# A change to a kernel

A Trainium2 kernel in Tile. Each change is traced through the code before it is run; then its result is given, and at the end why.

## The inputs

From the reference program:

~~~python
D_MODEL = 1024
BATCH = 1
SEQ = 256
DEPTH = 2
ATTN_HEADS = 16
HEAD_DIM = 64
ATTN_WIDTH = ATTN_HEADS * HEAD_DIM
IDX_HEADS = 8
IDX_DIM = 64
IDX_SCALE = (IDX_HEADS ** -0.5) * (IDX_DIM ** -0.5)
TOPK_MAX = 256
Q_BLOCK = 128
ROPE_THETA = 10000.0
D_INNER = 2 * D_MODEL
SSM_HEAD_DIM = 64
SSM_HEADS = D_INNER // SSM_HEAD_DIM
SSM_GROUPS = 4
HEADS_PER_GROUP = SSM_HEADS // SSM_GROUPS
D_STATE = 128
SSM_CONV = 4
SSM_CHUNK = 256
XBC_WIDTH = D_INNER + 2 * SSM_GROUPS * D_STATE
D_FF = 2816
FFN_CONV = 3
EPS = 1e-6
SPLITS = (ATTN_WIDTH, ATTN_WIDTH, ATTN_WIDTH, IDX_HEADS * IDX_DIM, IDX_DIM, IDX_HEADS,
          D_INNER, XBC_WIDTH, SSM_HEADS, D_MODEL, D_MODEL)
IN_WIDTH = sum(SPLITS)
SPLIT_POINTS = tuple(int(v) for v in np.cumsum(SPLITS)[:-1])
MLA_HEADS = 8
MLA_NOPE = 64
MLA_ROPE = 32
MLA_QK = MLA_NOPE + MLA_ROPE
MLA_V = 64
MLA_Q_RANK = 384
MLA_KV_RANK = 256
ROPE_BASE = 10000.0
GLA_HEADS = 4
GLA_DK = 64
GLA_DV = 128
GLA_GATE_RANK = 16
GLA_TAU = 16.0
def setup_inputs(seed=0):
    out = dict(first_inputs(seed))
    for name, value in second_inputs(seed + 1).items():
        if name != "x":
            out[name + "_2"] = value
    return out
def setup_inputs(seed=0):
    import zlib
    import numpy as np
    out = dict(_drawn_inputs(seed))
    spreads = {}
    factors = {'q_norm_g': 6.884,
     'k_norm_g': 6.712,
     'ssm_conv_b': 8.0,
     'd_skip': 3.078,
     'ffn_conv_b': 8.0,
     'norm1_g_2': 3.066,
     'mla_q_norm_g_2': 8.0,
     'mla_kv_norm_g_2': 8.0,
     'mla_q_head_g_2': 8.0,
     'mla_k_head_g_2': 8.0,
     'gla_b_gate_2': 3.114,
     'gla_out_g_2': 6.472,
     's5_lam_re_2': 64.0,
     's5_lam_im_2': 24.192,
     's5_b_re_2': 33.864,
     's5_b_im_2': 34.128,
     's5_c_re_2': 34.016,
     's5_c_im_2': 34.672,
     's5_log_dt_2': 25.488,
     's5_b_glu_2': 62.724,
     'gate_b_2': 8.0,
     'norm2_g_2': 4.225}
    for name, (base, spread) in spreads.items():
        noise = np.random.default_rng([zlib.crc32(name.encode()), seed]).standard_normal(out[name].shape)
        drawn = base * np.exp(spread * noise) if base else spread * noise
        out[name] = __import__('jax').numpy.asarray(drawn.astype(out[name].dtype))
    for name, factor in factors.items():
        out[name] = (out[name] * factor).astype(out[name].dtype)
    return out
~~~

## The kernel

This version passes the check below. Parts that the changes do not touch are left out, as marked.

~~~python
import math
from contextlib import ExitStack
import numpy as np
import concourse.bass as bass
import concourse.tile as tile
from concourse import mybir
from concourse._compat import with_exitstack
import concourse._compat as _compat
def _quiet(msg, *args, **kwargs):
    pass
_compat.warn_once_per_call_stack = _quiet
_compat.log.warn_once_per_call_stack = _quiet
F32 = mybir.dt.float32
F32R = mybir.dt.float32r
I32 = mybir.dt.int32
AF = mybir.ActivationFunctionType
OP = mybir.AluOpType
AX = mybir.AxisListType
EPS = 1e-6
RSQRT_BITS = 0x5F3759DF
T = 256
D = 1024
NEG = -3.0e38
SENT = -3.3e38
SPLIT_AT = -3.15e38
IDX_SCALE = (8 ** -0.5) * (64 ** -0.5)
TWO_PI = 2.0 * math.pi
MAGIC = 12582912.0
# ... lines 29 to 31 left out
PI_SAFE = 3.1415925
LOG1P = tuple(2.0 * x for x in (1.0, 0.33333158493, 0.20012426376, 0.13980713487, 0.14087332785))
SP = 1024
C_Q, C_K, C_V, C_IQ, C_IK, C_IW, C_Z, C_XBC, C_DT, C_GA, C_GM = (
    0, 1024, 2048, 3072, 3584, 3648, 3656, 5704, 8776, 8808, 9832)
E_CQ, E_CKV, E_KPE, E_GQ, E_GK, E_GV, E_GLR, E_GR, E_SU, E_GATE = (
    0, 384, 640, 672, 928, 1184, 1696, 1712, 2224, 2736)
def _slabs_t(name, l, col, kts, m=128):
    return [(name, l, kt * 128, col, m) for kt in kts]
ATTN_O = ((0, 0, 0, 1), (0, 1, 0, 1), (0, 1, 0, 1), (0, 0, 0, 1), (2, 0, 0, 0))
EARLY = (0, 4)
ADA_A = (range(16, 40), range(20, 40))
ADA_X = ((), ())
ADA_O = (range(40, 48), range(40, 48))
ADA_UP = range(8, 16)
ADA_O1 = range(8)
O_FREE = 32
ADA_DOWN = range(16, 20)
def weight_plan():
    plan = []
    def ada(l, cols):
        return [("ada", l, c) for c in cols]
    def mixed(slabs, extra):
        out, done = [], 0
        for i, s in enumerate(slabs):
            out.append(s)
            upto = len(extra) * (i + 1) // len(slabs)
            out += extra[done:upto]
            done = upto
        return out
# ... lines 62 to 146 left out
    out, stream, pos, col, parts = [], [], None, SP, 0
# ... lines 148 to 160 left out
def _cols(a):
    a = np.asarray(a).reshape(-1, 128)
    return np.ascontiguousarray(a.T)
def small_params(inp):
    items = []
    def add(key, a):
        items.append((key, a))
    for l in range(2):
# ... lines 169 to 179 left out
        add(("dtb", l), _cols(np.tile(np.asarray(inp["dt_bias"][l]), 4)))
        add(("alog", l), _cols(np.tile(np.asarray(inp["a_log"][l]), 4)))
# ... lines 182 to 190 left out
    at, n = {}, 0
    for key, a in items:
        at[key] = (n, a.shape[1])
        n += a.shape[1]
    return at, np.ascontiguousarray(np.concatenate([a for _, a in items], axis=1))
# ... lines 196 to 212 left out
    at, n = {}, 0
    for k, a in items.items():
        at[k] = (n, a.shape[1])
        n += a.shape[1]
    return at, np.ascontiguousarray(np.concatenate(list(items.values()), axis=1).astype(np.float32))
# ... lines 218 to 220 left out
    plan = weight_plan()
    places, stream = place(plan)
# ... lines 223 to 229 left out
    for s, at in zip(plan, places):
# ... lines 231 to 260 left out
class HL:
    def __init__(self, hi, lo, per=4):
        self.h, self.l, self.per = hi, lo, per
    def hi(self, k):
        return self.h[k // self.per][:, k % self.per, :]
    def lo(self, k):
        return self.l[k // self.per][:, k % self.per, :]
@with_exitstack
def program(ctx: ExitStack, tc: tile.TileContext, a, out, pp_at, cst_at):
    nc = tc.nc
    V, S, G, PE, SY = nc.vector, nc.scalar, nc.gpsimd, nc.tensor, nc.sync
    cpool = ctx.enter_context(tc.tile_pool(name="cpool", bufs=1))
    wpool = ctx.enter_context(tc.tile_pool(name="wpool", bufs=1))
    slots = ctx.enter_context(tc.tile_pool(name="slots", bufs=1))
    tmp = ctx.enter_context(tc.tile_pool(name="tmp", bufs=1))
    ps_mm = ctx.enter_context(tc.tile_pool(name="psmm", bufs=1, space=bass.MemoryType.PSUM))
    ps_x = ctx.enter_context(tc.tile_pool(name="psx", bufs=1, space=bass.MemoryType.PSUM))
    dram = ctx.enter_context(tc.tile_pool(name="dram", bufs=1, space=bass.MemoryType.DRAM))
    NSLOT = 21
    NFILL = 4
    PUP = 4
    PDN = 2
    LATE = 6
# ... lines 284 to 286 left out
    NTH = 2
    NSC = 2
    LAG = 2
    SHARE = {"w_ff2_2": 3, "w_ff1_2": 4, "w_ssm_o": 4, "w_out_2": 3}
    ADA_POOL = (3, 6, 9)
    CHAIN = 2
    SQ_PAIRS = (3, 3, 3, 3)
    SQ_ENG = G
    FF1_X = (4, 5)
    UP_X = (2,3)
    NORM_AT = (0, 3)
    cst = cpool.tile([128, a["cst"].shape[1]], F32, name="cst")
    pp = cpool.tile([128, a["pp"].shape[1]], F32, name="pp")
    ones = cpool.tile([128, 128], F32, name="ones")
    eps = cpool.tile([128, 1], F32, name="eps")
    hpi = cpool.tile([128, 1], F32, name="hpi")
    cact = slots.tile([128, 4, 256], F32, name="cact", tag="s4", bufs=NSLOT).rearrange("p a b -> p (a b)")
    S.dma_start(cact, bass.AP(tensor=a["c"].tensor, offset=a["c"].offset, ap=[[0, 128], [1, 1024]]))
    xns = [slots.tile([128, 4, 256], F32, name="xn", tag="s4", bufs=NSLOT) for _ in range(2)]
    xns = [x.rearrange("p a b -> p (a b)") for x in xns]
    for t in range(2):
        S.dma_start(xns[t], a["x"][t * 128:(t + 1) * 128])
    S.dma_start(cst, a["cst"])
    S.dma_start(pp, a["pp"])
    V.memset(ones, 1.0)
    V.memset(eps, EPS)
    V.memset(hpi, math.pi / 2)
    def C(key):
        o, n = cst_at[key]
        return cst[:, o:o + n]
    def P(key, j=None):
        o, n = pp_at[key]
        return pp[:, o:o + n] if j is None else pp[:, o + j:o + j + 1]
    ident = C("ident")
    def slot(dt=F32, name="s4"):
        return slots.tile([128, 4, 256], dt, name=name, tag="s4", bufs=NSLOT)
    def fill(name):
        return slots.tile([128, 4, 256], F32, name=name, tag="fill", bufs=NFILL)
    def t256(name="t256", dt=F32):
        return tmp.tile([128, 256], dt, name=name, tag="t256", bufs=N256)
    def t512(name="t512", dt=F32):
        return tmp.tile([128, 512], dt, name=name, tag="t512", bufs=N512)
    def t384(name):
        return tmp.tile([128, 384], F32, name=name, tag="t384", bufs=N384)
    def tiny(n, name="tiny"):
        return tmp.tile([128, n], F32, name=name, tag=f"tiny{n}", bufs={24: 1, 16: 4, 64: 1}.get(n, 8))
    def pmm():
        return ps_mm.tile([128, 512], F32, name="pmm", tag="pmm", bufs=4)
    def px():
        return ps_x.tile([128, 512], F32, name="px", tag="px", bufs=4)
    plan = weight_plan()
    places, stream = place(plan)
    AHEAD = 3
    NRAW = 5
    NHI = 4
    NLO = 3
    PRIO = 1500
    split = {}
    st = {"at": 0, "made": 0}
    until = {}
    wpos = [i for i, x in enumerate(stream) if x[0] == "w"]
    for k, i in enumerate(wpos):
        until[i] = wpos[k + AHEAD] if k + AHEAD < len(wpos) else len(stream) - 1
    first_use = {}
    for s, at in zip(plan, places):
        if at is not None:
            first_use.setdefault(at[0], s[0])
    def make(i):
        raw = wpool.tile([128, SP], F32, name="raw", tag="raw", bufs=NRAW)
        what = stream[i]
        with tc.high_priority(offset=PRIO):
            if what[0] == "w":
                st["load"] = SY.dma_start(raw, a["w"][what[1]]).ins
                hi = wpool.tile([128, SP], F32R, name="whi", tag="whi", bufs=NHI)
                lo = wpool.tile([128, SP], F32R, name="wlo", tag="wlo", bufs=NLO)
                S.activation(hi, raw, AF.Copy)
                name = first_use[i]
                eng = V if name in SHARE and what[1] % SHARE[name] == 0 else G
                eng.tensor_tensor(lo, raw, hi, OP.subtract)
                split[i] = (hi, lo)
            else:
                ada_part(raw, what[1], what[2])
    def need_ada(l, cols):
        for i, x in enumerate(stream):
            if x[0] == "ada" and x[1] == l and x[2] in cols:
                while st["made"] <= i:
                    make(st["made"])
                    st["made"] += 1
    def weight(n, name):
        while plan[st["at"]][0] == "ada":
            st["at"] += 1
        i = st["at"]
        assert plan[i][0] == name and plan[i][4] == n, (plan[i], name, n)
        pos, col = places[i]
        st["at"] += 1
        while st["made"] <= min(until[pos], len(stream) - 1):
            make(st["made"])
            st["made"] += 1
        hi, lo = split[pos]
        st["last"] = (pos, col, n)
        return hi[:, col:col + n], lo[:, col:col + n]
    def lin_t(name, src, kts, m=128, parts=(128,), n=T, ps=None):
        ps = pmm() if ps is None else ps
        kts = list(kts)
        for q, kt in enumerate(kts):
            if parts == (128,):
                wh, wl = weight(m, name)
            else:
                wh, wl = joined([(weight(c, name), st["last"])[1] for c in parts])
            PE.matmul(ps[:m, :n], wh, src.hi(kt), start=q == 0, stop=False)
            PE.matmul(ps[:m, :n], wh, src.lo(kt), start=False, stop=False)
            PE.matmul(ps[:m, :n], wl, src.hi(kt), start=False, stop=q == len(kts) - 1)
        return ps
    def joined(at):
        pos, col, n = at[0]
        for p, c, m in at[1:]:
            assert p == pos and c == col + n
            n += m
        hi, lo = split[pos]
        return hi[:, col:col + n], lo[:, col:col + n]
    def add_n(ps, src, kt, w, start, stop):
        n = w[0].shape[-1]
        for t in range(2):
            ts = slice(t * 128, t * 128 + 128)
            PE.matmul(ps[t][:, :n], src.hi(kt)[:, ts], w[0], start=start, stop=False)
            PE.matmul(ps[t][:, :n], src.hi(kt)[:, ts], w[1], start=False, stop=False)
            PE.matmul(ps[t][:, :n], src.lo(kt)[:, ts], w[0], start=False, stop=stop)
    def lin_n(name, src, kts, n):
        ps = [pmm(), pmm()]
        kts = list(kts)
        for q, kt in enumerate(kts):
            add_n(ps, src, kt, weight(n, name), q == 0, q == len(kts) - 1)
        return ps
    def evict(ps, dst, ss, at):
        S.activation(dst, ps, AF.Copy)
        sq = t512("sqn")
        S.activation(sq, ps, AF.Square)
        V.tensor_reduce(ss[:, at:at + 8], sq.rearrange("p (h d) -> p h d", d=64), AX.X, OP.add)
    def new_hl(n, name):
        k = (n + 3) // 4
        return HL([slot(F32R, name + "h") for _ in range(k)], [slot(F32R, name + "l") for _ in range(k)])
    def to_hl(dst, k, src, bias=None, scale=None, eng=None):
        if bias is not None:
            S.activation(dst.hi(k), src, AF.Identity, bias=bias)
            V.scalar_tensor_tensor(dst.lo(k), src, bias, dst.hi(k), OP.add, OP.subtract)
        elif scale is not None:
            S.activation(dst.hi(k), src, AF.Copy, scale=scale)
            V.scalar_tensor_tensor(dst.lo(k), src, scale, dst.hi(k), OP.mult, OP.subtract)
        else:
            S.activation(dst.hi(k), src, AF.Copy)
            (eng or V).tensor_tensor(dst.lo(k), src, dst.hi(k), OP.subtract)
    def rsqrt(v, n):
        q, r = tiny(n, "rq"), tiny(n, "rr")
        ri = r.bitcast(I32)
        V.tensor_scalar(ri, v.bitcast(I32), 1, None, OP.logical_shift_right)
        V.tensor_scalar(ri, ri, -1, RSQRT_BITS, OP.mult, OP.add)
        for _ in range(3):
            V.tensor_tensor(q, r, r, OP.mult)
            V.scalar_tensor_tensor(q, q, -0.5, v, OP.mult, OP.mult)
            V.scalar_tensor_tensor(r, q, 1.5, r, OP.add, OP.mult)
        return r
    def mean_eps(ss, n, width, eps_=EPS):
        v = tiny(n, "rv")
        V.tensor_scalar(v, ss, 1.0 / width, eps_, OP.mult, OP.add)
        return v
    def add_squares(ps, sq, first, last, col=0):
        for t in range(2):
            PE.matmul(ps[:, col + t:col + t + 1], sq[:, t * 128:(t + 1) * 128], ones[:, 0:1],
                      start=first and t == 0, stop=last, skip_group_check=True)
    def sumsq(tiles, ps=None, col=0, pairs=0):
        ps = px() if ps is None else ps
# ... lines 458 to 468 left out
    def spread(r, ps, col=0):
        for t in range(2):
            PE.matmul(ps[:, col + t * 128:col + (t + 1) * 128], r[:, t:t + 1].to_broadcast([128, 128]), ident,
                      start=True, stop=True)
        return ps[:, col:col + T]
    X = [slot(name="x"), slot(name="x")]
    def xt(j):
        return X[j // 4][:, j % 4, :]
    class Norm:
        def __init__(self, gcol=None, shift=None, late=0):
            self.ps, self.gcol = px(), gcol
            self.acc = tmp.tile([128, T], F32, name="nacc", tag="nacc", bufs=1)
            self.done, self.late, self.shift = 0, late, shift
            if shift is None:
                self.xg = None if gcol is None else new_hl(8, "xg")
            elif not late:
                self.room()
        def room(self):
            room = [[slot(dt, "xg").rearrange("p a b -> p (a b)")[:, :3 * (T + 2)].rearrange(
                "p (a b) -> p a b", a=3) for dt in (F32R, F32R)] for _ in range(3)]
            self.xg = HL([x for x, _ in room], [x for _, x in room], 3)
            for i, (x, y) in enumerate(room):
                n = min(3, 8 - 3 * i)
                s_ = self.shift[:, 3 * i:3 * i + n, None].to_broadcast([128, n, 2])
                S.activation(x[:, :n, T:], s_, AF.Copy)
                V.tensor_tensor(y[:, :n, T:], s_, x[:, :n, T:], OP.subtract)
        def add(self, j):
            sq = t256("sq") if j else self.acc
            S.activation(sq, xt(j), AF.Square)
            if 0 < j < 7:
                V.tensor_tensor(self.acc, self.acc, sq, OP.add)
            if j >= 6:
                add_squares(self.ps, self.acc if j == 6 else sq, j == 6, j == 7)
            if self.late and j == self.late:
                self.room()
            if self.gcol is not None and j >= self.late:
                for k in range(self.done, j + 1):
                    g = self.gcol[:, k:k + 1]
                    hi = self.xg.hi(k)[:, :T]
                    S.activation(hi, xt(k), AF.Identity, scale=g)
                    V.scalar_tensor_tensor(self.xg.lo(k)[:, :T], xt(k), g, hi, OP.mult, OP.subtract)
                self.done = j + 1
        def close(self):
            self.v = mean_eps(self.ps[:, :2], 2, D)
            self.r = tmp.tile([128, T], F32, name="nr", tag="nr", bufs=1)
            S.activation(self.r, spread(rsqrt(self.v, 2), px()), AF.Copy)
        def tile(self, h, j, gcol, shift=None):
            v = t256("nv")
            V.scalar_tensor_tensor(v, xt(j), gcol[:, j:j + 1], self.r, OP.mult, OP.mult)
            to_hl(h, j, v, None if shift is None else shift[:, j:j + 1])
    def reduce_angle(dst, ang, shape_like):
        n = shape_like("rn")
        V.tensor_scalar(n, ang, 1.0 / TWO_PI, MAGIC, OP.mult, OP.add)
        V.tensor_scalar(n, n, MAGIC, None, OP.subtract)
        V.scalar_tensor_tensor(dst, n, -CW1, ang, OP.mult, OP.add)
        V.scalar_tensor_tensor(dst, n, -CW2, dst, OP.mult, OP.add)
        V.scalar_tensor_tensor(dst, n, -CW3, dst, OP.mult, OP.add)
        V.tensor_scalar(dst, dst, PI_SAFE, -PI_SAFE, OP.min, OP.max)
    def sincos(sn, cs, r, scratch):
        S.activation(sn, r, AF.Sin)
        S.activation(scratch, r, AF.Abs)
        S.activation(cs, scratch, AF.Sin, bias=hpi, scale=-1.0)
    def log1pexp_neg(x, y, mk):
        e, z, z2 = mk("e"), mk("z"), mk("z2")
        S.activation(e, x, AF.Abs)
        S.activation(e, e, AF.Exp, scale=-1.0)
        V.tensor_scalar(z, e, 2.0, None, OP.add)
        V.reciprocal(z, z)
        V.tensor_tensor(z, z, e, OP.mult)
        V.tensor_tensor(z2, z, z, OP.mult)
        V.tensor_scalar(y, z2, LOG1P[4], None, OP.mult)
        for k in (3, 2, 1):
            V.scalar_tensor_tensor(y, y, LOG1P[k], z2, OP.add, OP.mult)
        V.scalar_tensor_tensor(y, y, LOG1P[0], z, OP.add, OP.mult)
    def transpose_to(dst, srcs, m, ncol):
        ps = px()
        for j, s in enumerate(srcs):
            PE.transpose(ps[:m, j * ncol:(j + 1) * ncol], s, ident[:ncol, :ncol])
        S.activation(dst, ps[:m, :len(srcs) * ncol].rearrange("p (j c) -> p j c", c=ncol), AF.Copy)
    cth = slot(name="cth").rearrange("p a b -> p (a b)")
    S.activation(cth, cact, AF.Tanh, scale=0.5)
    V.scalar_tensor_tensor(cact, cth, 1.0, cact, OP.add, OP.mult)
    mods = [cpool.tile([128, 48], F32, name=f"mod{l}") for l in range(2)]
    seg = [cpool.tile([128, 16, 4], F32, name=f"seg{l}") for l in range(2)]
# ... lines 553 to 557 left out
        at = col % 8 * 2 + col // 8
# ... lines 559 to 567 left out
    modb = [cpool.tile([128, 48], F32, name=f"modb{l}") for l in range(2)]
    gmod = [cpool.tile([128, 16], F32, name=f"gmod{l}") for l in range(2)]
    def ada_done(l, cols):
        if cols[0] < 16:
            V.tensor_reduce(mods[l][:, cols[0]:cols[-1] + 1:cols.step], seg[l][:, cols[0]:cols[-1] + 1:cols.step],
                            AX.X, OP.add)
        pick = lambda x: x[:, cols[0]:cols[-1] + 1:cols.step]
        V.tensor_tensor(pick(modb[l]), pick(mods[l]), pick(P(("b_ada", l))), OP.add)
    with tc.high_priority(offset=2 * PRIO):
        for t in range(2):
            xf = xns[t]
            for q in range(2):
                transpose_to(X[q][:, :, t * 128:(t + 1) * 128],
                             [xf[:, (q * 4 + j) * 128:(q * 4 + j + 1) * 128] for j in range(4)], 128, 128)
        norms = [Norm()]
        for j in range(8):
            norms[0].add(j)
    posi = cpool.tile([128, 2], I32, name="posi")
    S.dma_start(posi, a["pos"])
    posf = cpool.tile([128, 2], F32, name="posf")
    V.tensor_copy(posf, posi)
    rcos = cpool.tile([128, 2, 32], F32, name="rcos")
    rsin = cpool.tile([128, 2, 32], F32, name="rsin")
    ang = cpool.tile([128, 2, 32], F32, name="ang")
    for t in range(2):
        V.tensor_scalar(ang[:, t, :], C("inv"), posf[:, t:t + 1], None, OP.mult)
    angr = cpool.tile([128, 2, 32], F32, name="angr")
    reduce_angle(angr, ang, lambda n: tiny(64, n).rearrange("p (a b) -> p a b", a=2))
    sincos(rsin, rcos, angr, ang)
    def load_rows(ofs, n):
        rows = tmp.tile([128, 192], F32, name="rows", tag="rows", bufs=1)
        SY.dma_start(rows[:, :n], bass.AP(tensor=a["rows"].tensor, offset=a["rows"].offset + ofs,
                                          ap=[[0, 128], [1, n]]))
        return rows
    def gain_tables(rows, gofs, cos, sin, half, name):
        tb = tmp.tile([128, 4, 2, 32], F32, name=name, tag="gtab", bufs=2)
        g1 = rows[:, gofs:gofs + half][:, None, :].to_broadcast([128, 2, half])
        g2 = rows[:, gofs + half:gofs + 2 * half][:, None, :].to_broadcast([128, 2, half])
        for i, (c, g) in enumerate(((cos, g1), (sin, g2), (cos, g2), (sin, g1))):
            G.tensor_tensor(tb[:, i, :, :half], c, g, OP.mult)
        return tb
# ... lines 609 to 622 left out
    def attention(heads, qT, kT, scale, bias, vN, out_hl):
        for h0 in heads:
            pr = {}
            for t, hs in ((1, (h0, h0 + 2)), (1, (h0 + 1, h0 + 3)), (0, (h0, h0 + 2)), (0, (h0 + 1, h0 + 3))):
# ... lines 627 to 631 left out
                s = t512("sc") if t else tmp.tile([128, 256], F32, name="sc", tag="sc", bufs=NSC)
# ... lines 633 to 665 left out
    def scale1(l, ks):
        cs = slice(ks[0], ks[-1] + 1)
        ada_done(l, range(ks[0], 16, 8) if len(ks) == 1 else range(16))
        V.scalar_tensor_tensor(gmod[l][:, cs], modb[l][:, 8 + ks[0]:9 + ks[-1]], 1.0, P(("n1", l))[:, cs],
                               OP.add, OP.mult)
    def block1(l):
        nx = norms.pop()
        with tc.high_priority(offset=0 if l else 2 * PRIO):
# ... lines 674 to 679 left out
        for k in range(8):
# ... lines 681 to 683 left out
            elif k < EARLY[l]:
                sc, u = tiny(1, "sc"), t256("upre")
                S.activation(sc, first[k][:, T:T + 1], AF.Copy, scale=0.5)
                V.tensor_tensor(u, first[k][:, :T], nx.r, OP.mult)
                S.activation(ga[k // 4][:, k % 4, :], u, AF.Tanh, bias=sc, scale=0.5)
            nx.tile(h, k, g1, s1)
        rows = load_rows(l * 320, 128)
        wm = [joined([(weight(n, "w_in"), st["last"])[1] for n in (32, 64, 8)]) for _ in range(8)]
        ps, pn = px(), [[pmm(), pmm()] for _ in range(2)]
        for k in range(8):
            PE.matmul(ps[:104, :T], wm[k][0], h.hi(k), start=k == 0, stop=False)
            PE.matmul(ps[:104, :T], wm[k][0], h.lo(k), start=False, stop=False)
            PE.matmul(ps[:104, :T], wm[k][1], h.hi(k), start=False, stop=k == 7)
            for p_ in pn:
                add_n(p_, h, k, weight(512, "w_in"), k == 0, k == 7)
        misc = t256("misc")
        S.activation(misc[:104], ps[:104, :T], AF.Copy)
        mN = tmp.tile([128, 2, 104], F32, name="mN", tag="mN", bufs=1)
# ... lines 702 to 705 left out
        ss = {nm: tiny(32, "ss") for nm in "qk"}
# ... lines 707 to 712 left out
        dtcs = tmp.tile([64, 256], F32, name="dtcs", tag="dtcs", bufs=1)
# ... lines 714 to 728 left out
        dcN = tmp.tile([128, 2, 64], F32, name="dcN", tag="dcN", bufs=1)
        transpose_to(dcN, [dtcs[:, t * 128:(t + 1) * 128] for t in range(2)], 128, 64)
        csd = dram.tile([32, 256], F32, name=f"csd{l}")
# ... lines 732 to 747 left out
        bias = {}
        for t in (1, 0):
# ... lines 750 to 753 left out
            sc = tmp.tile([128, nk], F32, name="bias", tag=f"bias{t}", bufs=1)
# ... lines 755 to 766 left out
            for r in range(8):
                m8 = tiny(8, "m8")
                V.max(m8, sc)
                V.match_replace(sc, m8, sc, SENT)
            V.tensor_scalar(sc, sc, SPLIT_AT, NEG, OP.is_gt, OP.mult)
            V.tensor_tensor(sc, sc, cz, OP.min)
            bias[t] = sc
        TT = {}
        rs = {nm: rsqrt(mean_eps(ss[nm], 32, 64), 32) for nm in "qk"}
        for nm, gofs in (("q", 0), ("k", 64)):
            tb = gain_tables(rows, gofs, rcos, rsin, 32, "tb" + nm)
            TT[nm] = [slot(name=nm + "T"), slot(name=nm + "T")]
            for t in range(2):
                r = rs[nm][:, t * 16:(t + 1) * 16]
# ... lines 781 to 785 left out
                for q in range(2):
                    transpose_to(TT[nm][q][:, :, t * 128:(t + 1) * 128],
                                 [xr[:, (q * 4 + j) * 128:(q * 4 + j + 1) * 128] for j in range(4)], 128, 128)
        qT = lambda hh: TT["q"][hh // 8][64 * (hh % 2):64 * (hh % 2) + 64, (hh // 2) % 4, :]
        kT = lambda hh: TT["k"][hh // 8][64 * (hh % 2):64 * (hh % 2) + 64, (hh // 2) % 4, :]
        def conv(ps, kind, j, taps, dst):
            w = lambda i: P((kind + "w", l, i), j)
            S.activation(dst, ps, AF.Identity, bias=P((kind + "b", l), j), scale=w(taps - 1))
            for s in range(1, taps):
                V.scalar_tensor_tensor(dst[:, s:], ps[:, :T - s], w(taps - 1 - s), dst[:, s:], OP.mult, OP.add)
        def silu2(u):
            th = tmp.tile([128, 256], F32, name="th", tag="th", bufs=NTH)
            S.activation(th, u, AF.Tanh, scale=0.5)
            V.scalar_tensor_tensor(u, th, 1.0, u, OP.add, OP.mult)
# ... lines 800 to 824 left out
        ys = [None] * 4
        att = attention(range(0, 16, 4), qT, kT, 0.125, lambda t: bias[t],
                        lambda t, hh: vN[t][:, hh * 64:hh * 64 + 64], o)
        for n in range(16):
# ... lines 829 to 831 left out
            if j == 0:
                ys[g] = slot(name="xs")
            ps = lin_t("w_in", h, range(8))
            conv(ps[:, :T], "c", n, 4, ys[g][:, j, :])
            silu2(ys[g][:, j, :])
        for _ in att:
            pass
        y = HL([], [])
        def load_cs(g):
            out = []
            for half in range(2):
                csb = slot(name="csb")
                with tc.issue_after(st["load"]):
                    SY.dma_start(csb, bass.AP(tensor=csd.tensor, offset=csd.offset + g * 2048 + half * 1024,
                                              ap=[[0, 128], [256, 4], [1, 256]]))
                out.append(csb)
            return out
        def ssm_head(g):
            xs, xdt = ys[g], [t512("xdtn") for _ in range(2)]
            for t in range(2):
                pt = px()
                for j in range(4):
                    PE.transpose(pt[:, j * 128:(j + 1) * 128], xs[:, j, t * 128:(t + 1) * 128], ident)
                V.tensor_tensor(xdt[t].rearrange("p (h d) -> p h d", d=64), pt.rearrange("p (h d) -> p h d", d=64),
                                dcN[:, t, 32 + 8 * g:40 + 8 * g][:, :, None].to_broadcast([128, 8, 64]), OP.mult)
            return xdt
        def ssm_norm(g):
            xs = ys[g]
            r = rsqrt(mean_eps(sumsq([xs[:, j, :] for j in range(4)], pairs=SQ_PAIRS[g]), 2, 512, 16 * EPS), 2)
            yield
            r = spread(r, px())
            for j in range(4):
                V.scalar_tensor_tensor(xs[:, j, :], xs[:, j, :], P(("sg", l), g * 4 + j), r, OP.mult, OP.mult)
                if j == 0:
                    y.h.append(slot(F32R, "yh"))
                    y.l.append(slot(F32R, "yl"))
                to_hl(y, g * 4 + j, xs[:, j, :])
        def attn_out(n):
            for _ in range(n):
                j = next(outs)
                pa = lin_t("w_attn_o", o, range(8))
                gg = ga[j // 4][:, j % 4, :]
                V.scalar_tensor_tensor(gg, gg, 1.0, pa[:, :T], OP.add, OP.mult)
# ... lines 875 to 916 left out
        for _ in ssm_norm(3):
            pass
        attn_out(sum(ATTN_O[4]))
        mx = new_hl(8, "mx")
        for j in range(8):
            pa = lin_t("w_ssm_o", y, range(16))
            gg = gm[j // 4][:, j % 4, :]
# ... lines 924 to 929 left out
        V.scalar_tensor_tensor(g2, modb[l][:, 32:40], 1.0, P(("n2", l)), OP.add, OP.mult)
        nx = Norm(g2, s2)
        for j in range(8):
            ps = lin_t("w_out", mx, range(8))
            V.scalar_tensor_tensor(xt(j), ps[:, :T], modb[l][:, 16 + j:17 + j], xt(j), OP.mult, OP.add)
            nx.add(j)
        f = new_hl(22, "f")
        nx.close()
        first = [lin_t("w_up", nx.xg, range(8), n=T + 2, ps=px() if i in UP_X else None) for i in range(4 + len(UP_X))]
        h2 = new_hl(8, "h")
        us = []
        for j in range(8):
# ... lines 942 to 946 left out
            nx.tile(h2, j, g2, s2)
# ... lines 948 to 969 left out
        for j in range(8):
# ... lines 971 to 973 left out
            for _ in range(PDN):
                next(prep, None)
        for _ in prep:
            pass
    def s5_prep(l):
        flat = lambda x: x.rearrange("p a b -> p (a b)")
        lam = flat(slot(name="s5lam"))
        SY.dma_start(lam[:, 0:96], a["s5"][l][:, 0:96])
        b12, cc = flat(fill("s5b")), flat(slot(name="s5c"))
        SY.dma_start(b12, a["s5"][l][:, 96:1120])
        SY.dma_start(cc, a["s5"][l][:, 1120:2144])
        lre, lim, ldt = lam[:, 0:32], lam[:, 32:64], lam[:, 64:96]
# ... lines 986 to 990 left out
        step, re, im, th, lr = k32(), k32(), k32(), k32(), k32()
# ... lines 992 to 1050 left out
        gd = dram.tile([128, 128], F32, name=f"gd{l}")
# ... lines 1052 to 1059 left out
        S.activation(r4, re, AF.Exp, scale=4.0)
        yield
        kd = dram.tile([16, 32, 112], F32, name=f"kd{l}")
        wd = dram.tile([2, 128, 1024], F32, name=f"wd{l}")
        dpd = dram.tile([2, 128, 1024], F32, name=f"dpd{l}")
        phd = dram.tile([4, 128, 1024], F32, name=f"phd{l}")
        rd = dram.tile([128, 32], F32, name=f"rd{l}")
        s5_ready[l] = (kd, wd, dpd, phd, rd)
# ... lines 1068 to 1121 left out
    s5_ready = {}
    def s5_run(l, uT, ud):
# ... lines 1124 to 1126 left out
        yd = dram.tile([4, 2, 64, 256], F32, name=f"yd{l}")
# ... lines 1128 to 1130 left out
        def load_toep():
            with tc.issue_after(st["load"]):
                for e in range(2):
                    for j in range(4):
                        SY.dma_start(toep[e * 64 + j * 16:e * 64 + (j + 1) * 16],
                                     kd.rearrange("c (g e) x -> c e g x", e=2)[:, e, :, (3 - j) * 16:(3 - j) * 16 + 64])
        def load(q):
            if q % 2 == 0:
                w3, dp = (flat(fill(n)) for n in ("wst", "dpl"))
                held[:] = [w3.rearrange("p (g c) -> p g c", c=128), dp.rearrange("p (g c) -> p g c", c=64)]
            phs_ = flat(fill("phasel"))
            with tc.issue_after(st["load"]):
                if q % 2 == 0:
                    SY.dma_start(w3, wd[q // 2])
                SY.dma_start(phs_, phd[q])
                if q % 2 == 0:
                    SY.dma_start(dp, dpd[q // 2])
            return held[0], held[1], phs_
        held = []
# ... lines 1150 to 1208 left out
    def block2(l):
# ... lines 1210 to 1225 left out
        h = new_hl(8, "h")
        for j in range(8):
            nx.tile(h, j, nx.gcol)
        ps, v = px(), tiny(4, "cv")
        sums = (("cq", 3, "qng", 384), ("ckv", 2, "kvng", 256))
        for i, (nm, n, key, width) in enumerate(sums):
            sumsq([lat[nm][:, j, :] for j in range(n)], ps, 2 * i)
        for i, (nm, n, key, width) in enumerate(sums):
            V.scalar_tensor_tensor(v[:, 2 * i:2 * i + 2], ps[:, 2 * i:2 * i + 2], 1.0 / width, ve, OP.mult, OP.add)
        r4 = rsqrt(v, 4)
# ... lines 1236 to 1242 left out
        kpe = tmp.tile([128, 2, 48], F32, name="kpe", tag="kpe", bufs=1)
        transpose_to(kpe, [misc[:48, t * 128:(t + 1) * 128] for t in range(2)], 128, 48)
        uT, uj = slot(name="uT"), slot(name="uj")
        ud = dram.tile([4, 2, 4, 16, 4, 64], F32, name=f"ud{l}")
# ... lines 1247 to 1255 left out
            ps = lin_t(w, h, range(8))
            S.activation(gr[:, j, :], ps[:, :T], AF.Tanh, scale=0.5)
            V.scalar_tensor_tensor(gr[:, j, :], gr[:, j, :], 1.0, ps[:, :T], OP.add, OP.mult)
        steps = s5_run(l, uT, ud)
        rows = load_rows(l * 320 + 128, 192)
        src = []
        vs = flat(slot(name="mv")).rearrange("p (f t h d) -> p f t h d", f=2, t=2, d=64)
# ... lines 1263 to 1295 left out
        S.activation(en, bc, AF.Exp, scale=-1.0)
# ... lines 1297 to 1319 left out
        ob, oa = new_hl(4, "ob"), new_hl(4, "oa")
        def mla_heads(hf):
            TT = heads[hf]
# ... lines 1323 to 1345 left out
        def chains():
            for hf in range(2):
                yield from mla_heads(hf)
            yield from gla(l, eb, gqf, gkf, ke, gvN, gr, ob)
            for hf in range(2):
                yield from attention((4 * hf,), lambda hh: heads[hf]["q"][:96, hh % 4, :],
                                     lambda hh: heads[hf]["k"][:96, hh % 4, :], 96 ** -0.5,
                                     lambda t: C("caus")[:, 128 - 128 * t:],
                                     lambda t, hh: vs[:, hf, t, hh % 4], oa)
# ... lines 1355 to 1357 left out
        for n in range(24):
# ... lines 1359 to 1366 left out
            S.activation(gates[br][j // 4][:, j % 4, :], ps[:, :T], AF.Tanh,
                         bias=gbh[:, br * 8 + j:br * 8 + j + 1], scale=0.5)
        for _ in chain:
            pass
        def branch(br, nm, src_):
            for j in range(8):
                ps = lin_t(nm, src_, range(4))
                gg = gates[br][j // 4][:, j % 4, :]
                V.scalar_tensor_tensor(gg, gg, 1.0, ps[:, :T], OP.add, OP.mult)
                if br != 1:
                    g0 = gates[1][j // 4][:, j % 4, :]
                    V.tensor_tensor(g0, g0, gg, OP.add)
                if br == 2:
                    to_hl(mg, j, g0, scale=0.5)
        branch(1, "w_br_gla_2", ob)
        branch(0, "w_br_mla_2", oa)
        for _ in steps:
# ... lines 1384 to 1389 left out
        oc = new_hl(4, "oc")
        bgh = tiny(4, "bgh")
        V.tensor_scalar(bgh, P(("bglu", l)), 0.5, None, OP.mult)
        for j in range(4):
            ps = lin_t("s5_w_glu_2", yhl, range(4))
            t = t256("oc")
            S.activation(t, ps[:, :T], AF.Tanh, bias=bgh[:, j:j + 1], scale=0.5)
            V.scalar_tensor_tensor(t, t, 1.0, y5[:, j, :], OP.add, OP.mult)
            to_hl(oc, j, t, scale=0.5)
        mg = new_hl(8, "mg")
        branch(2, "w_br_s5_2", oc)
        nx = Norm(P(("m2", l)))
        for j in range(8):
            ps = lin_t("w_out_2", mg, range(8))
            V.tensor_tensor(xt(j), ps[:, :T], xt(j), OP.add)
            nx.add(j)
        nx.close()
        first = [lin_t("w_ff1_2", nx.xg, range(8), ps=px() if i in FF1_X else None) for i in range(4 + len(FF1_X))]
        h2 = new_hl(8, "h")
        for j in range(8):
            nx.tile(h2, j, nx.gcol)
# ... lines 1411 to 1422 left out
        for j in range(8):
            ps = lin_t("w_ff2_2", f, range(32))
            V.tensor_tensor(xt(j), ps[:, :T], xt(j), OP.add)
            if l == 0:
                nx.add(j)
    def gla(l, ef, gqf, gkf, ke, gvN, gr, ob):
        f512 = t512
        kN = f512("kN").rearrange("p (t c) -> p t c", t=2)
        for t in range(2):
# ... lines 1432 to 1490 left out
        for j in range(2):
# ... lines 1492 to 1497 left out
            for q in range(2):
                to_hl(ob, 2 * j + q, oo[:, q * 256:(q + 1) * 256], scale=0.5)
            yield
    for l in range(2):
        block1(l)
    for l in range(2):
        block2(l)
    ons = [slot(name="on") for _ in range(2)]
    for q in range(2):
        for t in range(2):
# ... lines 1508 to 1511 left out
def kernel(**inputs):
# ... lines 1513 to 1516 left out
    pp_at, _ = small_params({k: np.asarray(v) for k, v in inputs.items()})
    cst_at, _ = constants()
    aps, feed = {}, {}
    for name, v in arrays.items():
        feed[f"in_{name}"] = v
        aps[name] = nc.dram_tensor(f"in_{name}", v.shape, mybir.dt.from_np(v.dtype), kind="ExternalInput").ap()
    out = nc.dram_tensor("out_x", (1, T, D), F32, kind="ExternalOutput").ap()
# ... lines 1524 to 1528 left out
~~~

## The check

Each version is built for the chip and then run in the instruction-level simulator with its race detector on. The run must end, and the outputs must be finite and agree with the reference within bounds. A version can fail by a data race, a semaphore race, a deadlock, NaN or inf, wrong values, a read of memory that it has not written, or a refusal by the build. The simulator fills memory that was never written with NaN and refuses most reads of bytes that still belong to an earlier tile. Tile gives a tile its slot at its first write; tiles of one tag take their slots in the order in which the code first writes them, while other ready work may be reordered; a deadlock over slots is found when the kernel is built.

## Change 1, to the kernel above

~~~diff
--- before.py
+++ after.py
@@ -12,6 +12,7 @@
 _compat.log.warn_once_per_call_stack = _quiet
 F32 = mybir.dt.float32
 F32R = mybir.dt.float32r
+BF16 = mybir.dt.bfloat16
 I32 = mybir.dt.int32
 AF = mybir.ActivationFunctionType
 OP = mybir.AluOpType
@@ -265,6 +266,8 @@
         return self.h[k // self.per][:, k % self.per, :]
     def lo(self, k):
         return self.l[k // self.per][:, k % self.per, :]
+TAP = None
+STAGES = None
 @with_exitstack
 def program(ctx: ExitStack, tc: tile.TileContext, a, out, pp_at, cst_at):
     nc = tc.nc
@@ -276,6 +279,9 @@
     ps_mm = ctx.enter_context(tc.tile_pool(name="psmm", bufs=1, space=bass.MemoryType.PSUM))
     ps_x = ctx.enter_context(tc.tile_pool(name="psx", bufs=1, space=bass.MemoryType.PSUM))
     dram = ctx.enter_context(tc.tile_pool(name="dram", bufs=1, space=bass.MemoryType.DRAM))
+    def tap(name, ap):
+        if TAP is not None:
+            TAP(nc, name, ap)
     NSLOT = 21
     NFILL = 4
     PUP = 4
@@ -290,33 +296,39 @@
     SHARE = {"w_ff2_2": 3, "w_ff1_2": 4, "w_ssm_o": 4, "w_out_2": 3}
     ADA_POOL = (3, 6, 9)
     CHAIN = 2
+    PRIO = 1500
+    PP0 = 56
     SQ_PAIRS = (3, 3, 3, 3)
     SQ_ENG = G
     FF1_X = (4, 5)
     UP_X = (2,3)
     NORM_AT = (0, 3)
-    cst = cpool.tile([128, a["cst"].shape[1]], F32, name="cst")
-    pp = cpool.tile([128, a["pp"].shape[1]], F32, name="pp")
+    cst = [cpool.tile([128, n], F32, name="cst") for n in (128, a["cst"].shape[1] - 128)]
+    pp = [cpool.tile([128, n], F32, name="pp") for n in (PP0, a["pp"].shape[1] - PP0)]
     ones = cpool.tile([128, 128], F32, name="ones")
     eps = cpool.tile([128, 1], F32, name="eps")
     hpi = cpool.tile([128, 1], F32, name="hpi")
     cact = slots.tile([128, 4, 256], F32, name="cact", tag="s4", bufs=NSLOT).rearrange("p a b -> p (a b)")
-    S.dma_start(cact, bass.AP(tensor=a["c"].tensor, offset=a["c"].offset, ap=[[0, 128], [1, 1024]]))
     xns = [slots.tile([128, 4, 256], F32, name="xn", tag="s4", bufs=NSLOT) for _ in range(2)]
     xns = [x.rearrange("p a b -> p (a b)") for x in xns]
-    for t in range(2):
-        S.dma_start(xns[t], a["x"][t * 128:(t + 1) * 128])
-    S.dma_start(cst, a["cst"])
-    S.dma_start(pp, a["pp"])
+    with tc.high_priority(offset=3 * PRIO):
+        for t, q in enumerate((SY, S)):
+            q.dma_start(xns[t], a["x"][t * 128:(t + 1) * 128])
+        SY.dma_start(cst[0], a["cst"][:, :128])
+        S.dma_start(cact, bass.AP(tensor=a["c"].tensor, offset=a["c"].offset, ap=[[0, 128], [1, 1024]]))
+        S.dma_start(pp[0], a["pp"][:, :PP0])
+    S.dma_start(cst[1], a["cst"][:, 128:])
+    S.dma_start(pp[1], a["pp"][:, PP0:])
     V.memset(ones, 1.0)
     V.memset(eps, EPS)
     V.memset(hpi, math.pi / 2)
     def C(key):
         o, n = cst_at[key]
-        return cst[:, o:o + n]
+        return cst[1][:, o - 128:o - 128 + n] if o else cst[0]
     def P(key, j=None):
         o, n = pp_at[key]
-        return pp[:, o:o + n] if j is None else pp[:, o + j:o + j + 1]
+        p, o = (pp[0], o) if o < PP0 else (pp[1], o - PP0)
+        return p[:, o:o + n] if j is None else p[:, o + j:o + j + 1]
     ident = C("ident")
     def slot(dt=F32, name="s4"):
         return slots.tile([128, 4, 256], dt, name=name, tag="s4", bufs=NSLOT)
@@ -340,9 +352,8 @@
     NRAW = 5
     NHI = 4
     NLO = 3
-    PRIO = 1500
     split = {}
-    st = {"at": 0, "made": 0}
+    st = {"at": 0, "made": 0, "first": 0, "end": len(stream)}
     until = {}
     wpos = [i for i, x in enumerate(stream) if x[0] == "w"]
     for k, i in enumerate(wpos):
@@ -369,6 +380,8 @@
     def need_ada(l, cols):
         for i, x in enumerate(stream):
             if x[0] == "ada" and x[1] == l and x[2] in cols:
+                if i < st["first"]:
+                    make(i)
                 while st["made"] <= i:
                     make(st["made"])
                     st["made"] += 1
@@ -379,7 +392,7 @@
         assert plan[i][0] == name and plan[i][4] == n, (plan[i], name, n)
         pos, col = places[i]
         st["at"] += 1
-        while st["made"] <= min(until[pos], len(stream) - 1):
+        while st["made"] <= min(until[pos], st["end"] - 1):
             make(st["made"])
             st["made"] += 1
         hi, lo = split[pos]
@@ -475,8 +488,12 @@
     def xt(j):
         return X[j // 4][:, j % 4, :]
     class Norm:
-        def __init__(self, gcol=None, shift=None, late=0):
-            self.ps, self.gcol = px(), gcol
+        def __init__(self, gcol=None, shift=None, late=0, ss=None):
+            self.gcol = gcol
+            if ss is not None:
+                self.ss = ss
+                return
+            self.ss = px()[:, :2]
             self.acc = tmp.tile([128, T], F32, name="nacc", tag="nacc", bufs=1)
             self.done, self.late, self.shift = 0, late, shift
             if shift is None:
@@ -498,7 +515,7 @@
             if 0 < j < 7:
                 V.tensor_tensor(self.acc, self.acc, sq, OP.add)
             if j >= 6:
-                add_squares(self.ps, self.acc if j == 6 else sq, j == 6, j == 7)
+                add_squares(self.ss, self.acc if j == 6 else sq, j == 6, j == 7)
             if self.late and j == self.late:
                 self.room()
             if self.gcol is not None and j >= self.late:
@@ -509,7 +526,7 @@
                     V.scalar_tensor_tensor(self.xg.lo(k)[:, :T], xt(k), g, hi, OP.mult, OP.subtract)
                 self.done = j + 1
         def close(self):
-            self.v = mean_eps(self.ps[:, :2], 2, D)
+            self.v = mean_eps(self.ss, 2, D)
             self.r = tmp.tile([128, T], F32, name="nr", tag="nr", bufs=1)
             S.activation(self.r, spread(rsqrt(self.v, 2), px()), AF.Copy)
         def tile(self, h, j, gcol, shift=None):
@@ -542,6 +559,7 @@
         V.scalar_tensor_tensor(y, y, LOG1P[0], z, OP.add, OP.mult)
     def transpose_to(dst, srcs, m, ncol):
         ps = px()
+        w = 512 // len(srcs) if len(srcs) > 4 else 128
         for j, s in enumerate(srcs):
             PE.transpose(ps[:m, j * ncol:(j + 1) * ncol], s, ident[:ncol, :ncol])
         S.activation(dst, ps[:m, :len(srcs) * ncol].rearrange("p (j c) -> p j c", c=ncol), AF.Copy)
@@ -573,15 +591,20 @@
                             AX.X, OP.add)
         pick = lambda x: x[:, cols[0]:cols[-1] + 1:cols.step]
         V.tensor_tensor(pick(modb[l]), pick(mods[l]), pick(P(("b_ada", l))), OP.add)
+    stages = STAGES or ["b10", "b11", "b20", "b21"]
     with tc.high_priority(offset=2 * PRIO):
         for t in range(2):
             xf = xns[t]
             for q in range(2):
                 transpose_to(X[q][:, :, t * 128:(t + 1) * 128],
                              [xf[:, (q * 4 + j) * 128:(q * 4 + j + 1) * 128] for j in range(4)], 128, 128)
-        norms = [Norm()]
-        for j in range(8):
-            norms[0].add(j)
+        sqs = tiny(8, "xsq").rearrange("p (t q) -> p t q", t=2)
+        sqx = slot(name="sqx").rearrange("p a b -> p (a b)")
+        for t in range(2):
+            for q in range(4):
+                S.activation(sqx[:, :256], xns[t][:, q * 256:(q + 1) * 256], AF.Square, accum_out=sqs[:, t, q:q + 1])
+        norms = [Norm(P(("m1", int(stages[0][2]))) if stages[0][1] == "2" else None, ss=tiny(2, "xss"))]
+        V.tensor_reduce(norms[0].ss, sqs, AX.X, OP.add)
     posi = cpool.tile([128, 2], I32, name="posi")
     S.dma_start(posi, a["pos"])
     posf = cpool.tile([128, 2], F32, name="posf")
@@ -687,6 +710,7 @@
                 V.tensor_tensor(u, first[k][:, :T], nx.r, OP.mult)
                 S.activation(ga[k // 4][:, k % 4, :], u, AF.Tanh, bias=sc, scale=0.5)
             nx.tile(h, k, g1, s1)
+        tap(f"h1_{l}", [h.hi(k) for k in range(8)])
         rows = load_rows(l * 320, 128)
         wm = [joined([(weight(n, "w_in"), st["last"])[1] for n in (32, 64, 8)]) for _ in range(8)]
         ps, pn = px(), [[pmm(), pmm()] for _ in range(2)]
@@ -771,6 +795,7 @@
             V.tensor_scalar(sc, sc, SPLIT_AT, NEG, OP.is_gt, OP.mult)
             V.tensor_tensor(sc, sc, cz, OP.min)
             bias[t] = sc
+            tap(f"bias{t}_{l}", [bias[t]])
         TT = {}
         rs = {nm: rsqrt(mean_eps(ss[nm], 32, 64), 32) for nm in "qk"}
         for nm, gofs in (("q", 0), ("k", 64)):
@@ -788,6 +813,7 @@
                                  [xr[:, (q * 4 + j) * 128:(q * 4 + j + 1) * 128] for j in range(4)], 128, 128)
         qT = lambda hh: TT["q"][hh // 8][64 * (hh % 2):64 * (hh % 2) + 64, (hh // 2) % 4, :]
         kT = lambda hh: TT["k"][hh // 8][64 * (hh % 2):64 * (hh % 2) + 64, (hh // 2) % 4, :]
+        tap(f"qT_{l}", [TT["q"][j // 4][:, j % 4, :] for j in range(8)])
         def conv(ps, kind, j, taps, dst):
             w = lambda i: P((kind + "w", l, i), j)
             S.activation(dst, ps, AF.Identity, bias=P((kind + "b", l), j), scale=w(taps - 1))
@@ -836,6 +862,7 @@
             silu2(ys[g][:, j, :])
         for _ in att:
             pass
+        tap(f"oat_{l}", [o.hi(k) for k in range(8)])
         y = HL([], [])
         def load_cs(g):
             out = []
@@ -917,6 +944,7 @@
         for _ in ssm_norm(3):
             pass
         attn_out(sum(ATTN_O[4]))
+        tap(f"y_{l}", [ys[k // 4][:, k % 4, :] for k in range(16)])
         mx = new_hl(8, "mx")
         for j in range(8):
             pa = lin_t("w_ssm_o", y, range(16))
@@ -933,6 +961,7 @@
             ps = lin_t("w_out", mx, range(8))
             V.scalar_tensor_tensor(xt(j), ps[:, :T], modb[l][:, 16 + j:17 + j], xt(j), OP.mult, OP.add)
             nx.add(j)
+        tap(f"xm_{l}", [xt(k) for k in range(8)])
         f = new_hl(22, "f")
         nx.close()
         first = [lin_t("w_up", nx.xg, range(8), n=T + 2, ps=px() if i in UP_X else None) for i in range(4 + len(UP_X))]
@@ -975,6 +1004,7 @@
                 next(prep, None)
         for _ in prep:
             pass
+        tap(f"xf_{l}", [xt(k) for k in range(8)])
     def s5_prep(l):
         flat = lambda x: x.rearrange("p a b -> p (a b)")
         lam = flat(slot(name="s5lam"))
@@ -1226,6 +1256,7 @@
         h = new_hl(8, "h")
         for j in range(8):
             nx.tile(h, j, nx.gcol)
+        tap(f"h2_{l}", [h.hi(k) for k in range(8)])
         ps, v = px(), tiny(4, "cv")
         sums = (("cq", 3, "qng", 384), ("ckv", 2, "kvng", 256))
         for i, (nm, n, key, width) in enumerate(sums):
@@ -1256,6 +1287,9 @@
             ps = lin_t(w, h, range(8))
             S.activation(gr[:, j, :], ps[:, :T], AF.Tanh, scale=0.5)
             V.scalar_tensor_tensor(gr[:, j, :], gr[:, j, :], 1.0, ps[:, :T], OP.add, OP.mult)
+        if l not in s5_ready:
+            for _ in s5_prep(l):
+                pass
         steps = s5_run(l, uT, ud)
         rows = load_rows(l * 320 + 128, 192)
         src = []
@@ -1368,6 +1402,8 @@
                          bias=gbh[:, br * 8 + j:br * 8 + j + 1], scale=0.5)
         for _ in chain:
             pass
+        tap(f"ob_{l}", [ob.hi(k) for k in range(4)])
+        tap(f"oa_{l}", [oa.hi(k) for k in range(4)])
         def branch(br, nm, src_):
             for j in range(8):
                 ps = lin_t(nm, src_, range(4))
@@ -1396,6 +1432,7 @@
             S.activation(t, ps[:, :T], AF.Tanh, bias=bgh[:, j:j + 1], scale=0.5)
             V.scalar_tensor_tensor(t, t, 1.0, y5[:, j, :], OP.add, OP.mult)
             to_hl(oc, j, t, scale=0.5)
+        tap(f"oc_{l}", [oc.hi(k) for k in range(4)])
         mg = new_hl(8, "mg")
         branch(2, "w_br_s5_2", oc)
         nx = Norm(P(("m2", l)))
@@ -1403,6 +1440,7 @@
             ps = lin_t("w_out_2", mg, range(8))
             V.tensor_tensor(xt(j), ps[:, :T], xt(j), OP.add)
             nx.add(j)
+        tap(f"xm2_{l}", [xt(k) for k in range(8)])
         nx.close()
         first = [lin_t("w_ff1_2", nx.xg, range(8), ps=px() if i in FF1_X else None) for i in range(4 + len(FF1_X))]
         h2 = new_hl(8, "h")
@@ -1425,6 +1463,7 @@
             V.tensor_tensor(xt(j), ps[:, :T], xt(j), OP.add)
             if l == 0:
                 nx.add(j)
+        tap(f"xf2_{l}", [xt(k) for k in range(8)])
     def gla(l, ef, gqf, gkf, ke, gvN, gr, ob):
         f512 = t512
         kN = f512("kN").rearrange("p (t c) -> p t c", t=2)
@@ -1498,10 +1537,17 @@
             for q in range(2):
                 to_hl(ob, 2 * j + q, oo[:, q * 256:(q + 1) * 256], scale=0.5)
             yield
-    for l in range(2):
-        block1(l)
-    for l in range(2):
-        block2(l)
+    start = {"b10": ("w_in", 0), "b11": ("w_in", 1), "b20": ("w_in_2", 0), "b21": ("w_in_2", 1)}
+    order = ["b10", "b11", "b20", "b21"]
+    at = [next(i for i, x in enumerate(plan) if x[:2] == start[k]) for k in order]
+    first, last = order.index(stages[0]), order.index(stages[-1])
+    if first:
+        st["at"] = at[first]
+        st["made"] = st["first"] = places[at[first]][0]
+    if last < 3:
+        st["end"] = max(x[0] for x in places[:at[last + 1]] if x is not None) + 1
+    for s in stages:
+        (block1 if s[1] == "1" else block2)(int(s[2]))
     ons = [slot(name="on") for _ in range(2)]
     for q in range(2):
         for t in range(2):
~~~

### Trace

1. The diff, hunk by hunk.
 - `BF16`, `TAP = None`, `STAGES = None`, and a `tap` helper: names only.
 - `PRIO` moves up; `PP0 = 56` is new. `cst` and `pp` each become a list of two `cpool` tiles.
 - The input DMAs are reordered over SY and S at `offset=3 * PRIO`. The tails `cst[1]` and `pp[1]` are loaded on S at normal priority.
 - `C` and `P` choose a half.
 - `st` gains `first` and `end`; `need_ada` and `weight` use them.
 - `Norm` takes `ss=`; `self.ss` replaces `self.ps`. `transpose_to` gains an unused `w`.
 - The first norm uses eight Squares with `accum_out` into `sqs` (tag `tiny8`), scratch `sqx` (tag `s4`), then a reduce into `xss` (tag `tiny2`).
 - Taps are inserted; `s5_prep` runs if `l not in s5_ready`; a staged driver replaces the two loops.

2. Taps. `if TAP is not None` guards the call and `TAP = None`. The argument lists only build views such as `h.hi(k)`, so no instruction is emitted. Names in the lists (`o`, `ys`, `ob`, `oa`, `oc`) exist at those points by the surrounding lines.

3. Driver. `STAGES` is None, so `stages = ["b10","b11","b20","b21"]`; `first = 0`, `last = 3`. Neither `if first` nor `if last < 3` is taken. Order: `block1(0)`, `block1(1)`, `block2(0)`, `block2(1)`, as before. `at` needs plan entries starting ("w_in", 0) and so on; `weight_plan` is partly left out, so whether each entry is found is not printed. `_slabs_t` puts name and layer first, which fits `x[:2]`.

4. Weight stream. `st["first"] = 0`, so `i < st["first"]` is never true. `st["end"] = len(stream)`, so the bound is still `len(stream) - 1`. Slots `raw`, `whi` and `wlo` see the same sequence.

5. First norm, values. `xns[t]` holds token t*128+p on partition p, with 1024 features. For t=0, q=0 the Square reads columns 0:256 and accumulates into `sqs[:, 0, 0:1]`; the last trip, t=1, q=3, reads 768:1024 into `sqs[:, 1, 3:4]`. `V.tensor_reduce(norms[0].ss, sqs, AX.X, OP.add)` reduces [128,2,4] to [128,2]. The old `add_squares` put in column t the sum over all features of token t*128+m, on partition m. Same layout, so `mean_eps(self.ss, 2, D)` gets the same quantity. All eight `sqs` columns are written before the reduce, which Tile orders by data. The eight trips overwrite `sqx[:, :256]` on one engine, and nobody reads it. On `accum_out`, the Trainium skill's activation-table page says the fp32 results are summed along the free dimension into the accumulator, so each 256-wide sum is the right one.

6. First norm, attributes. With `ss` given, `__init__` returns before `acc`, `xg` and `late`. `norms[0].add` is no longer called for this object. `close` sets `v` and `r`; `tile` uses `self.r`. Does `block1(0)` read `nx.xg`? Lines 674 to 679 are left out; `EARLY[0] = 0` means the printed `first[k]` branch is not taken for l = 0. Other norms use `self.ss = px()[:, :2]`, and `add_squares` writes columns 0 and 1 of it, within range.

7. `C` and `P`. `ident` is taken as `cst[0]` when its offset is 0 and then has 128 columns; other keys map to `cst[1][:, o - 128:...]`. The order in `constants` and the alignment of 56 to a key boundary lie in omitted lines. Widths add up to the old totals, so space does not grow there.

8. Input loads. `xns`, `cst[0]`, `cact` and `pp[0]` are each written whole before their readers. `xns` and `cact` keep the tag `s4` among 21 slots. Two hardware queues issue the loads; Tile's semaphores order each reader.

9. The two halves as pool tiles. The lines are:
 `cst = [cpool.tile([128, n], F32, name="cst") for n in (128, a["cst"].shape[1] - 128)]`
 `pp = [cpool.tile([128, n], F32, name="pp") for n in (PP0, ...)]`
 No tag is given and `cpool` is opened with `bufs=1`. A tile without `tag=` or `offset=` takes its tag from its name, and tiles of one tag share `bufs` slots sized to the largest. Is it possible that the tag comes from something else, making the halves separate? `mods = [cpool.tile([128, 48], F32, name=f"mod{l}") for l in range(2)]` is also a comprehension in the same pool, and the passing version works with different names. `seg`, `modb` and `gmod` also carry `{l}`. If the assigned variable or the source line set the tag, those pairs would share one slot too. This fits a tag that follows the name. So both `cst` halves have tag "cst" with one slot, and both `pp` halves tag "pp" with one slot.

10. Slot walk for tag "cst". First write: `SY.dma_start(cst[0], ...)`, which takes the only slot. Second: `S.dma_start(cst[1], a["cst"][:, 128:])`, which needs that slot released. Release of `cst[0]` depends on all its accessors. `ident = C("ident")` is `cst[0]`, read by every `PE.transpose` in `transpose_to`, by `spread` and by `ssm_head`. These occur in `block1`, and in `block2` through `transpose_to(kpe, ...)`.
 `cst[1]` is read by `V.tensor_scalar(ang[:, t, :], C("inv"), ...)`, which makes `rcos` and `rsin`, used by `gain_tables` for q and k. The transposes into `TT["q"]` come after that and read `ident`. So: `cst[1]` load waits for the release of `cst[0]`; that release waits for the `TT` transposes; those wait for `rcos`/`rsin`; those wait for the `cst[1]` load. A closed cycle.

11. Tag "pp" likewise. `pp[1]` waits for `pp[0]` to be released. Which keys sit in columns 0:56 is left out, but by its size part of it is read for a layer's modulation, while later parameters such as `P(("m2", l))` may be elsewhere. This cycle is not needed for the finding, since step 10 closes by itself.

12. Could other work reorder around it? No: the dependence in step 10 is on data and on the slot, so no order of ready instructions frees it. Also the slot wait never exposes old bytes, because Tile withholds the slot rather than overwriting it; so a stale read does not come first.

13. Weighing. Taps, weight stream and norm arithmetic close on printed lines. The omitted lines of `block1` and the parameter layout carry small unknowns. The certain fault is the shared one-slot tag of `cst` (and `pp`): expected is a slot deadlock found while the kernel is built, before any value is computed. The remaining doubt is whether an untagged repeated name really shares a slot.

Verdict before the run: it deadlocks (chance of passing: 8 in 100).

### Result

The version deadlocked.

~~~text
DeadlockException: Deadlock detected!
Tile cst_76 (needed by I-90, InstDMACopy from kernel.py::320) is waiting for a slot of tag 'cst' (without tag= or offset=, a tile's tag is its name) of pool 'cpool' (bufs=1); all of that tag's slots are held by cst_75.
Tile pp_78 (needed by I-91, InstDMACopy from kernel.py::321) is waiting for a slot of tag 'pp' (without tag= or offset=, a tile's tag is its name) of pool 'cpool' (bufs=1); all of that tag's slots are held by pp_77.
Tile rows_8441 (needed by I-8442, InstDMACopy from kernel.py::622) is waiting for a slot of tag 'rows' (without tag= or offset=, a tile's tag is its name) of pool 'tmp' (bufs=1); all of that tag's slots are held by rows_395.
Tile s5b_5787 (needed by I-5789, InstDMACopy from kernel.py::1013) is waiting for a slot of tag 'fill' of pool 'slots' (bufs=4); all of that tag's slots are held by ga_188, ga_189, gm_190, gm_191.
Tile pmm_1928 (needed by I-1938, InstMatmult from kernel.py::409) is waiting for a slot of tag 'pmm' (without tag= or offset=, a tile's tag is its name) of pool 'psmm' (bufs=4); all of that tag's slots are held by pmm_1749, pmm_1791, pmm_1840, pmm_1879.
Tile wlo_1935 (needed by I-1937, InstTensorTensor from kernel.py::376) is waiting for a slot of tag 'wlo' (without tag= or offset=, a tile's tag is its name) of pool 'wpool' (bufs=3); all of that tag's slots are held by wlo_1798, wlo_1844, wlo_1886.
Tile whi_1976 (needed by I-1978, InstActivation from kernel.py::373) is waiting for a slot of tag 'whi' (without tag= or offset=, a tile's tag is its name) of pool 'wpool' (bufs=4); all of that tag's slots are held by whi_1797, whi_1843, whi_1885, whi_1934.
Tile raw_2126 (needed by I-2127, InstDMACopy from kernel.py::572) is waiting for a slot of tag 'raw' (without tag= or offset=, a tile's tag is its name) of pool 'wpool' (bufs=5); all of that tag's slots are held by raw_1932, raw_1974, raw_2020, raw_2059, raw_2108.
[cut]
~~~

## Trying a fix

Steps 9 and 10 found this fault, and step 11 its twin: cst_76 waits for the one slot of tag 'cst' that cst_75 holds, and pp_78 for the one that pp_77 holds. A repair can give each half its own name, hence its own slot, as `mods` does.

~~~diff
--- before.py
+++ after.py
@@ -304,6 +304,6 @@
     UP_X = (2,3)
     NORM_AT = (0, 3)
-    cst = [cpool.tile([128, n], F32, name="cst") for n in (128, a["cst"].shape[1] - 128)]
-    pp = [cpool.tile([128, n], F32, name="pp") for n in (PP0, a["pp"].shape[1] - PP0)]
+    cst = [cpool.tile([128, n], F32, name=f"cst{i}") for i, n in enumerate((128, a["cst"].shape[1] - 128))]
+    pp = [cpool.tile([128, n], F32, name=f"pp{i}") for i, n in enumerate((PP0, a["pp"].shape[1] - PP0))]
     ones = cpool.tile([128, 128], F32, name="ones")
     eps = cpool.tile([128, 1], F32, name="eps")
~~~

With the names `cst0`, `cst1`, `pp0` and `pp1` each half has a slot of its own, so neither tail load waits for a release. The two widths of each pair add up to the old tile, apart from padding. The remaining risks are the key boundaries at 128 and 56, which rest on left-out lines, and a second slot cycle from `sqx` or the early loads that the first message hid. Both look small. Chance of passing: 82 in 100.

The patched version passed the check.

The run confirms that four distinct names, a slot each, remove the deadlock, and that the key boundaries, which the forecast rested on left-out lines, hold under the check; the patched version was not run on a chip. The patch cures the fault for the check and adds no order. It gives up nothing of the change: the split and the early loads stay. A distinct `tag=` on each half would serve as well. Neither pair was renamed alone.

## Why change 1 failed

The rule that decides the case is that a tile without `tag=` or `offset=` has its name as its tag, and that tiles of one tag share that tag's `bufs` slots in their pool; the message itself states the first half. Before the change `cst` and `pp` were one tile each in `cpool`, so no second tile asked for the single slot of either tag.

On a chip. The build stops while the instructions are being ordered, so no program exists and nothing reaches a chip.

The trace in hindsight. The verdict before the run was right, by the right cause: steps 9 and 10 decided it. Step 9 inferred the tag rule from names such as `mod{l}`; the message confirms it and settles the doubt left in step 13. Step 11 left the `pp` cycle open, and the message lists that pair as waiting too. Steps 3, 6 and 7 rested on left-out lines of `weight_plan`, `block1` and `constants`; the pass of the patched version, which differs only in the names, speaks for them under this check.

To carry over. When several tiles of one pool have to stay live together, check that their tags have slots enough for them, by names or tags of their own or by `bufs`. A tile without `tag=` or `offset=` has its name as its tag, and a first write that finds all slots of its tag held waits for a release; if that release depends on the waiting write, the build deadlocks.
